# A change to a kernel

A Trainium2 kernel in Tile. Each change is traced through the code before it is run; then its result is given, and at the end why.

## The inputs

From the reference program:

~~~python
D_MODEL = 1024
BATCH = 1
SEQ = 512
DEPTH = 1
CHUNK = 64
MAX_STREAM_CHUNKS = 64
POOL_WINDOWS = (2, 4, 8, 16)
POOL_GROUPS = len(POOL_WINDOWS)
D_POOL = D_MODEL // 2
POOL_GW = D_POOL // POOL_GROUPS
D_CONV = D_MODEL // 2
CONV_WIDTH = 31
N_HEADS = 8
QK_NOPE = 64
QK_ROPE = 32
V_HEAD = 64
Q_LORA = 384
KV_LORA = 256
ROPE_THETA = 10000.0
Q_BLOCK = 128
N_BRANCH = 3
OFF_CONV = D_POOL
OFF_Q = OFF_CONV + 2 * D_CONV
OFF_KV = OFF_Q + Q_LORA
OFF_KR = OFF_KV + KV_LORA
OFF_GATE = OFF_KR + QK_ROPE
D_IN = OFF_GATE + N_BRANCH * D_MODEL
IN_SPLITS = (OFF_CONV, OFF_Q, OFF_KV, OFF_KR, OFF_GATE)
N_EXPERTS = 16
N_GROUPS = 4
EXPERTS_PER_GROUP = N_EXPERTS // N_GROUPS
TOPK_GROUPS = 1
TOP_K = 2
D_EXPERT = 512
MOE_BLOCK = 128
D_PLE = 256
DEEPNORM_ALPHA = (2 * DEPTH) ** 0.25
DEEPNORM_BETA = (8 * DEPTH) ** -0.25
LN_EPS = 1e-5
RMS_EPS = 1e-6
kernel_name = 'hybrid_pool_conv_mla_moe_deepnorm'
~~~

The reference program's inputs, by name, type and shape:

~~~text
x: float32 [1, 512, 1024]
p: float32 [1, 1, 512, 256]
positions: int32 [1, 512]
ln_in_g: float32 [1024]
ln_in_b: float32 [1024]
w_in: float32 [1, 1024, 5280]
b_gate: float32 [1, 3, 1024]
pool_w: float32 [1, 4, 128, 128]
pool_scale: float32 [1, 512]
pool_proj: float32 [1, 512, 1024]
conv_dw: float32 [1, 31, 512]
conv_b: float32 [1, 512]
conv_ln_g: float32 [1, 512]
conv_ln_b: float32 [1, 512]
conv_proj: float32 [1, 512, 1024]
q_norm_g: float32 [1, 384]
w_uq: float32 [1, 384, 768]
kv_norm_g: float32 [1, 256]
w_ukv: float32 [1, 256, 1024]
mla_proj: float32 [1, 512, 1024]
w_out: float32 [1, 1024, 1024]
ln1_g: float32 [1, 1024]
ln1_b: float32 [1, 1024]
w_router: float32 [1024, 16]
router_bias: float32 [16]
exp_w_up: float32 [1, 16, 1024, 1024]
exp_w_down: float32 [1, 16, 512, 1024]
ple_proj: float32 [1, 256, 1024]
ple_gate: float32 [1, 1024, 1024]
ln2_g: float32 [1, 1024]
ln2_b: float32 [1, 1024]
~~~

## The kernel

This version passes the check below. Parts that the changes do not touch are left out, as marked.

~~~python
import itertools
import math
from collections import deque
from contextlib import ExitStack
import concourse.bass as bass
import concourse.tile as tile
from concourse import mybir
from concourse._compat import with_exitstack
from concourse.masks import make_identity
F32 = mybir.dt.float32
F32R = mybir.dt.float32r
BF = mybir.dt.bfloat16
I32 = mybir.dt.int32
AF = mybir.ActivationFunctionType
OP = mybir.AluOpType
AX = mybir.AxisListType
PSUM = bass.MemoryType.PSUM
DRAM = bass.MemoryType.DRAM
P = 128
T = 512
D = 1024
KD = D // P
NT = T // P
NH = 8
E = 16
F = 512
CW = 31
ALPHA = 2.0 ** 0.25
LN_EPS = 1e-5
RMS_EPS = 1e-6
OFF_CONV = 512
OFF_Q = 1536
OFF_GATE = 2208
D_IN = 5280
SCALE = 96 ** -0.5
NEG = -1e30
NU = 13
NV = 10
NR2 = 0
NR3 = 4
NP2 = 3
NP3 = 2
LA = 3
UA = 3
NR = 8
NS = 6
PLE_AT = (1, 3)
def sl(i, n=P):
    return slice(i * n, (i + 1) * n)
@with_exitstack
def trunk_kernel(ctx: ExitStack, tc: tile.TileContext, a, out, dbg=None):
    nc = tc.nc
    dbg = dbg or {}
    def pool(stack, name, side="left", **kw):
        return stack.enter_context(tc.tile_pool(name=name, bufs=1, side=side, reuse_waits="tile", **kw))
    const = pool(ctx, "const")
    small = pool(ctx, "small")
    ring = pool(ctx, "ring")
    psum = pool(ctx, "psum", space=PSUM)
    dram = pool(ctx, "dram", space=DRAM)
    mix, mrg, late, late2 = ExitStack(), ExitStack(), ExitStack(), ExitStack()
    pers = pool(ctx, "pers")
    gen = pool(mix, "gen")
    right = pool(mrg, "right", side="right")
    h_d = dram.tile([T, D], F32, name="h_d")
    h1_d = dram.tile([T, D], F32, name="h1_d")
    mg_d = dram.tile([D, T], F32, name="mg_d")
    th_d = dram.tile([D, T], F32, name="th_d")
    acc_d = dram.tile([T + P, D], F32, name="acc_d")
    def unit(name, shape, dt=F32R):
        return gen.tile([P] + list(shape), dt, name=name, tag="u", bufs=NU)
    def punit(name, shape, dt=F32R):
        return pers.tile([P] + list(shape), dt, name=name, tag="v", bufs=NV)
    def runit(name, shape, dt=F32R):
        return right.tile([P] + list(shape), dt, name=name, tag="r", bufs=NR)
    def wide(name, n=T, dt=F32):
        return gen.tile([P, n], dt, name=name, tag="s", bufs=NS)
    def keep2k(name, n=T, dt=F32):
        return gen.tile([P, n], dt, name=name, tag="zc", bufs=6)
    def tiny(name, n, bufs=3, dt=F32):
        return small.tile([P, n], dt, name=name, bufs=bufs)
    def acc(name):
        return psum.tile([P, 512], F32, name=name, tag="acc", bufs=4)
    def trp(name, dt=F32):
        return psum.tile([P, 512], dt, name=name, tag="tr", bufs=2)
    def rows(v, i0, n):
        return bass.AP(tensor=v.tensor, offset=v.offset + i0 * P, ap=[[P, n], [1, P]])
    def bcast(v, off, n):
        return bass.AP(tensor=v.tensor, offset=v.offset + off, ap=[[0, P], [1, n]])
    def tok(v, tt, n, w):
        return bass.AP(tensor=v.tensor, offset=v.offset + tt * P * w, ap=[[w, P], [1, n]])
    def wsrc(v, off, ld, nk, ncol):
        return bass.AP(tensor=v.tensor, offset=v.offset + off, ap=[[ld, P], [P * ld, nk], [1, ncol]])
    def split(raw, hi, lo, scale=None):
        if scale is None:
            nc.scalar.activation(hi, raw, AF.Copy)
            nc.vector.tensor_tensor(out=lo, in0=raw, in1=hi.bitcast(F32), op=OP.subtract)
        else:
            nc.scalar.activation(hi, raw, AF.Copy, scale=scale)
            nc.vector.scalar_tensor_tensor(out=lo, in0=raw, scalar=scale, in1=hi.bitcast(F32),
                                           op0=OP.mult, op1=OP.subtract)
    def mm3(o, lhs, rhs, first, last):
        nc.tensor.matmul(o, lhs[0], rhs[0], start=first, stop=False)
        nc.tensor.matmul(o, lhs[0], rhs[1], start=False, stop=False)
        nc.tensor.matmul(o, lhs[1], rhs[0], start=False, stop=last)
    ALL = slice(None)
    def pair(hl, *idx):
        return hl[0][idx], hl[1][idx]
    chunks = []
    ready = {}
    def want(key, name, off, ld, nk, ncol, alloc=None, gains=None):
        chunks.append((key, name, off, ld, nk, ncol, alloc, gains))
    raws = []
    emitted = [0]
    def raw_tile(key, shape):
        return gen.tile([P] + shape, F32, name="raw", tag="raw", bufs=3)
    def next_hl(nk, ncol):
        return [ring.tile([P, nk, ncol], F32R, name=n, tag=n, bufs=3) for n in ("whi", "wlo")]
    def emit_raw():
        key, name, off, ld, nk, ncol = chunks[len(raws)][:6]
        raw = raw_tile(key, [nk, ncol])
        nc.sync.dma_start(raw, wsrc(a[name], off, ld, nk, ncol))
        raws.append(raw)
    def emit_chunk():
        i = emitted[0]
        emitted[0] += 1
        key, alloc, gains = chunks[i][0], chunks[i][6], chunks[i][7]
        while len(raws) <= i:
            emit_raw()
        raw = raws[i]
        nk, ncol = raw.shape[1:]
        hl = (alloc or next_hl)(nk, ncol)
        if gains is None:
            split(raw, hl[0], hl[1])
        else:
            for k in range(nk):
                split(raw[:, k, :], hl[0][:, k, :], hl[1][:, k, :], vcol(*gains[k]))
        ready[key] = hl
    def take(key, ahead=2):
        i = next(i for i, c in enumerate(chunks) if c[0] == key)
        while emitted[0] < min(i + 1 + ahead, half_chunks):
            emit_chunk()
        while len(raws) < min(i + 4, half_chunks):
            emit_raw()
        return ready.pop(key)
    def junk(n):
        return gen.tile([P, D], BF, name="jk", tag="fa", bufs=1)[:, :n]
# ... lines 148 to 161 left out
    def layer_norm(x, g, b, parts=1):
        nm, rs = layer_stats(x, D)
        w = D // parts
        nc.vector.scalar_tensor_tensor(out=x[:, :w], in0=x[:, :w], scalar=nm, in1=g[:, :w], op0=OP.add, op1=OP.mult)
        for i in range(parts):
            c = sl(i, w)
            if i:
                nc.vector.scalar_tensor_tensor(out=x[:, c], in0=x[:, c], scalar=nm, in1=g[:, c],
                                               op0=OP.add, op1=OP.mult)
            nc.vector.scalar_tensor_tensor(out=x[:, c], in0=x[:, c], scalar=rs, in1=b[:, c],
                                           op0=OP.mult, op1=OP.add)
    def load_gb(g, b, alloc):
        r = []
        for n, v in (("lng", g), ("lnb", b)):
            t = alloc(n, [D], F32)
            nc.sync.dma_start(t, bcast(v, 0, D))
            r.append(t)
        return r
    def dump(name, tt, src):
        if name in dbg:
            nc.gpsimd.dma_start(dbg[name][sl(tt), :], src)
    xt = []
    def load_x(tt):
        x = punit("xt", [D], F32)
        nc.sync.dma_start(x, tok(a["x"], tt, D, D))
        xt.append(x)
    load_x(0)
    gb_in = load_gb(a["ln_in_g"], a["ln_in_b"], punit)
    for tt in range(1, NT):
        load_x(tt)
    ident = const.tile([P, P], F32, name="ident")
    make_identity(nc, ident)
    mhalf = const.tile([P, 8], F32, name="mhalf")
    nc.vector.memset(mhalf, -0.5)
    warm = small.tile([P, 1], F32, name="warm", bufs=1)
# ... lines 197 to 208 left out
    def want_qkv(hf):
        want(("uq", hf, 0), "w_uq", 384 * hf, 768, 2, 384, gains=[("q_norm_g", 0), ("q_norm_g", 1)])
        want(("uq", hf, 1), "w_uq", 384 * hf + 2 * P * 768, 768, 1, 384, gains=[("q_norm_g", 2)])
        want(("ukv", hf), "w_ukv", 512 * hf, D, 2, 512, gains=[("kv_norm_g", 0), ("kv_norm_g", 1)])
    def want_gates(br, proj):
        for m in range(KD):
            want(("gl", br, m), "w_in", OFF_GATE + br * D + P * m, D_IN, KD, P)
            if proj and m % 2 == 0:
                want(("pj", br, m // 2), proj, P * m, D, 4, 256)
# ... lines 218 to 226 left out
    for n in range(2):
        for q in range(4):
            want(("wo", n, q), "w_out", 2 * q * P * D + 512 * n, D, 2, 512)
    def want_ple(q):
        for j in range(2):
            want(("pg", q, j), "ple_gate", 256 * q + 4 * j * P * D, D, 4, 256)
        want(("pp", q), "ple_proj", 256 * q, D, 2, 256)
    def want_expert(part, e, n):
        nk = 4 if part == "xu" else 2
        for q in range(nk):
            want((part, e, n, q), {"xu": "exp_w_up", "xd": "exp_w_down"}[part],
                 e * 2 * nk * P * D + 2 * q * P * D + 512 * n, D, 2, 512)
    want_ple(0)
    want_ple(1)
    want_expert("xu", 0, 0)
    for e in range(E):
        want_expert("xu", e, 1)
        if e + 1 < E:
            want_expert("xu", e + 1, 0)
        for n in range(2):
            want_expert("xd", e, n)
        if e in PLE_AT:
            want_ple(2 + PLE_AT.index(e))
    def new_T(name, alloc):
        return [[alloc(f"{name}{s}{q}", [2, T]) for q in range(KD // 2)] for s in range(2)]
    def kT_of(hl, k, cols):
        return hl[0][k // 2][:, k % 2, cols], hl[1][k // 2][:, k % 2, cols]
    def transpose_split(src, tt, hl):
        for q in range(4):
            pp = trp("tp")
            for k in range(2):
                nc.tensor.transpose(pp[:, sl(k)], src[:, sl(2 * q + k)], ident)
            split(pp[:, :256].rearrange("p (k c) -> p k c", k=2), hl[0][q][:, :, sl(tt)], hl[1][q][:, :, sl(tt)])
    hT = new_T("hT", unit)
    for tt in range(NT):
# ... lines 262 to 264 left out
        transpose_split(xt[tt], tt, hT)
    def w_in_tile(o, w, cols=ALL):
        for k in range(KD):
            mm3(o[:, cols], pair(w, ALL, k, ALL), kT_of(hT, k, cols), k == 0, k == KD - 1)
# ... lines 269 to 271 left out
    first = {}
    for key in (("ca", 0), ("cg", 0), ("ca", 1)):
        first[key] = (acc("c0"), take(key))
# ... lines 275 to 277 left out
    vr = gen.tile([64, P], F32, name="vr", tag="s", bufs=NS)
# ... lines 279 to 286 left out
    dwr = gen.tile([32, 512], F32, name="dwr", tag="s", bufs=NS)
    nc.sync.dma_start(dwr[:CW, :], bass.AP(tensor=a["conv_dw"].tensor, offset=a["conv_dw"].offset,
                                              ap=[[512, CW], [1, 512]]))
    pos_i = gen.tile([P, NT], I32, name="pos_i", bufs=1)
    nc.sync.dma_start(pos_i, bass.AP(tensor=a["positions"].tensor, offset=a["positions"].offset,
                                       ap=[[1, P], [P, NT]]))
    vec = gen.tile([P, nvec], F32, name="vec", bufs=1)
# ... lines 294 to 296 left out
    vhalf = gen.tile([P, nvec], F32, name="vhalf", bufs=1)
    nc.vector.tensor_scalar(vhalf, vec, 0.5, None, op0=OP.mult)
    dw = gen.tile([P, 4, 32], F32, name="dw", bufs=1)
# ... lines 300 to 304 left out
    def vcol(name, i, half=False):
        c = vo[name] + i
        return (vhalf if half else vec)[:, c:c + 1]
    def conv_tile(key):
        if key in first:
            return first[key][0]
        ps = acc("c1")
        w_in_tile(ps, take(key))
        return ps
    for m in range(4):
        pa = conv_tile(("ca", m))
        pg = conv_tile(("cg", m))
        th = wide("th")
        nc.scalar.activation(th, pg, AF.Tanh, scale=0.5)
# ... lines 319 to 334 left out
    def tap(n):
        for _ in range(n):
            next(tap_it, None)
    def conv_norm():
        nrm = []
        for tt in range(NT):
# ... lines 341 to 362 left out
    def zero_acc(zr):
        nc.gpsimd.memset(zr, 0.0)
        for i in range(NT + 1):
            nc.gpsimd.dma_start(acc_d[sl(i), :].rearrange("p (n c) -> p n c", n=2),
                                zr[:, None, :].to_broadcast([P, 2, 512]))
    zero_acc(wide("zr"))
    posf = gen.tile([P, NT], F32, name="posf", bufs=1)
    nc.vector.tensor_copy(posf, pos_i)
    invf = gen.tile([P, 16], F32, name="invf", bufs=1)
    for j in range(16):
        nc.gpsimd.memset(invf[:, j:j + 1], float(10000.0 ** (-j / 16.0)))
    ang = gen.tile([P, NT, 16], F32, name="ang", bufs=1)
    for tt in range(NT):
        nc.vector.tensor_scalar(ang[:, tt, :], invf, posf[:, tt:tt + 1], None, op0=OP.mult)
    cs = gen.tile([P, 2, NT, 16], F32, name="cs", bufs=1)
# ... lines 378 to 381 left out
    for s, (turn, lag) in enumerate(((0.25, 0.5 * math.pi), (0.0, 0.0))):
        kk = gen.tile([P, NT, 16], F32, name="kk", bufs=2)
        nc.vector.tensor_scalar(kk, ang, 1.0 / (2.0 * math.pi), turn, op0=OP.mult, op1=OP.add)
        nc.vector.tensor_scalar(kk, kk, magic, magic, op0=OP.add, op1=OP.subtract)
        rr = gen.tile([P, NT, 16], F32, name="rr", bufs=2)
# ... lines 387 to 393 left out
    cos2 = gen.tile([P, NT, 2, 16], F32, name="cos2", bufs=1)
    sin2 = gen.tile([P, NT, 2, 16], F32, name="sin2", bufs=1)
# ... lines 396 to 399 left out
    def rope(o, x, tt, n):
        c = cos2[:, tt:tt + 1]
        s = sin2[:, tt:tt + 1]
        if n > 1:
            c = c.to_broadcast([P, n, 2, 16])
            s = s.to_broadcast([P, n, 2, 16])
        ta = gen.tile([P, n, 2, 16], F32, name="ropea", tag=f"ropea{n}", bufs=2)
        tb = gen.tile([P, n, 2, 16], F32, name="ropeb", tag=f"ropeb{n}", bufs=2)
        nc.vector.tensor_tensor(out=ta, in0=x, in1=c, op=OP.mult)
        nc.vector.tensor_tensor(out=tb, in0=x, in1=s, op=OP.mult)
        nc.vector.tensor_tensor(out=o[:, :, 0, :], in0=ta[:, :, 0, :], in1=tb[:, :, 1, :], op=OP.add)
        nc.vector.tensor_tensor(out=o[:, :, 1, :], in0=ta[:, :, 1, :], in1=tb[:, :, 0, :], op=OP.add)
    rcnt = gen.tile([P, 16], F32, name="rcnt", bufs=1)
# ... lines 413 to 418 left out
    krot = gen.tile([P, NT, 1, 2, 16], F32, name="krot", bufs=1)
# ... lines 420 to 440 left out
    def latents_T(tt, latq, latk):
        for k in range(5):
            pp = trp("tl")
            src = latq[:, sl(k)] if k < 3 else latk[:, sl(k - 3)]
            nc.tensor.transpose(pp[:, :P], src, ident)
            split(pp[:, :P], cT[k][:, 0, sl(tt)], cT[k][:, 1, sl(tt)])
    for tt in range(NT):
# ... lines 448 to 470 left out
    def pool_map(g):
        ps = acc("pg")
        mm3(ps, pair(pw, ALL, g, ALL), (mh[0][g // 2][:, g % 2, :], mh[1][g // 2][:, g % 2, :]), True, True)
        split(ps, pm[0][g // 2][:, g % 2, :], pm[1][g // 2][:, g % 2, :], vcol("pool_scale", g))
# ... lines 475 to 505 left out
        def heads_T(tt, qa, ka):
            for src, dst in ((qa, qT), (ka, kT)):
                for j in range(2):
                    pp = trp("tqk")
                    for h in range(2):
                        nc.tensor.transpose(pp[:96, sl(h)], src[:, 2 * j + h, :], ident)
                    split(pp[:96, :256].rearrange("p (h c) -> p h c", h=2), dst[j][0][:96, :, sl(tt)],
                          dst[j][1][:96, :, sl(tt)])
        for tt in range(NT):
# ... lines 515 to 518 left out
    def attend(t, h, qp):
# ... lines 520 to 524 left out
        if j == 0 and qp == 0:
            fas[h // 2] = gen.tile([P, T], F32, name="fa", tag="fa", bufs=1)
        fa = fas[h // 2]
        nk = 2 * qp + 2
        ph = [[gen.tile([P, 2, 256], F32R, name=f"pT{s}", tag="pt", bufs=5) for s in range(2)] for _ in range(qp + 1)]
        for s in range(2):
            nc.gpsimd.memset(ph[qp][s][:, 1, 0:P].bitcast(F32), 0.0)
        for qb in (2 * qp, 2 * qp + 1):
            n = P * (qb + 1)
            nn = max(n, 256)
            ps = psum.tile([P, 512], F32, name="sc", tag="sc", bufs=2)
# ... lines 536 to 555 left out
        po = psum.tile([P, 512], F32, name="po", tag="sc", bufs=2)
# ... lines 557 to 569 left out
    def gate(br, m):
        ps = acc("gl")
        w_in_tile(ps, take(("gl", br, m)))
        th = wide("th")
        nc.scalar.activation(th, ps, AF.Tanh, scale=0.5, bias=vcol("b_gate", br * KD + m, True))
        return th
    wp = {}
    def project(br, m, src, th, part):
        if m % 2 == 0:
            wp[br] = take(("pj", br, m // 2))
        py = acc("y")
        for k in range(4):
            mm3(py, pair(wp[br], ALL, k, sl(m % 2)), (src(0, k), src(1, k)), k == 0, k == 3)
        nc.vector.scalar_tensor_tensor(out=th, in0=th, scalar=1.0, in1=py, op0=OP.add, op1=OP.mult)
        if part:
            pt_ = wide("part")
            nc.gpsimd.dma_start(pt_, mg_d[sl(m), :])
            nc.vector.tensor_tensor(out=th, in0=th, in1=pt_, op=OP.add)
# ... lines 588 to 592 left out
        th = gate(0, m)
# ... lines 594 to 599 left out
        th = gate(1, m)
# ... lines 601 to 604 left out
        th = gate(2, m)
# ... lines 606 to 612 left out
        th = wide("thc")
# ... lines 614 to 616 left out
        nc.scalar.activation(hi, th, AF.Copy, scale=0.5)
# ... lines 618 to 621 left out
    manual.enter_context(tc.manual_schedule())
    resid = pool(ctx, "resid")
    moe = pool(ctx, "moe")
    lateA = pool(late, "lateA")
    res = pool(late2, "res")
    def lunit(name, shape, dt=F32R):
        return lateA.tile([P] + list(shape), dt, name=name, bufs=1)
    def wide(name, n=T, dt=F32):
        return moe.tile([P, n], dt, name=name, tag="s", bufs=3)
    def junk(n):
        return moe.tile([P, D], BF, name="jk", tag="s", bufs=3)[:, :n]
    def rt(n, *s, dt=F32):
        return moe.tile([P] + list(s), dt, name=n, bufs=1)
    raw_slots = deque([(pers, "v", NV)] * NV + [(moe, "mr2", NR2)] * NR2)
    hl_slots = deque([(ring, ("whi", "wlo"), 3)] * 3 + [(res, ("rhi", "rlo"), NP2)] * NP2)
    def raw_tile(key, shape):
        pl, tag, n = raw_slots[0]
        raw_slots.rotate(-1)
        return pl.tile([P] + shape, F32, name="raw", tag=tag, bufs=n)
    def next_hl(nk, ncol):
        pl, tags, n = hl_slots[0]
        hl_slots.rotate(-1)
        return [pl.tile([P, nk, ncol], F32R, name=t, tag=t, bufs=n) for t in tags]
    def prefetch():
        while len(raws) < min(emitted[0] + len(raw_slots), len(chunks)):
            emit_raw()
    def take(key, ahead=None):
        i = next(i for i, c in enumerate(chunks) if c[0] == key)
        while emitted[0] < min(i + 1 + (LA if ahead is None else ahead), len(chunks)):
            emit_chunk()
            prefetch()
        return ready.pop(key)
    def gather(si, xg):
        nc.gpsimd.indirect_dma_start(out=xg, out_offset=None, in_=h1_d[:, :],
                                     in_offset=bass.IndirectOffsetOnAxis(ap=si, axis=0),
                                     bounds_check=T - 1, oob_is_err=False)
        return xg
    def advance(n):
        for _ in range(n):
            emit_chunk()
            prefetch()
    first_raws = emitted[0] + 8
    while len(raws) < first_raws:
        emit_raw()
    h1 = []
    for tt in range(NT):
        h1.append(resid.tile([P, D], F32, name=f"h1{tt}", bufs=1))
        nc.gpsimd.dma_start(h1[tt], h_d[sl(tt), :])
    gb1 = load_gb(a["ln1_g"], a["ln1_b"], lambda n, s_, dt: res.tile([P] + s_, dt, name=n, bufs=1))
    rw = rt("rw", KD, E)
    nc.sync.dma_start(rw, wsrc(a["w_router"], 0, E, KD, E))
    pt = [wide(f"pt{j}").rearrange("p (t c) -> p t c", t=2) for j in range(2)]
    for j in range(2):
        nc.sync.dma_start(pt[j], bass.AP(tensor=a["p"].tensor, offset=a["p"].offset + j * 2 * P * 256,
                                         ap=[[256, P], [P * 256, 2], [1, 256]]))
    rbias = rt("rbias", E)
    nc.sync.dma_start(rbias, bcast(a["router_bias"], 0, E))
    prefetch()
    h1T = [lunit(f"h1T{s_}", [KD, T]) for s_ in range(2)]
    pT = [lunit(f"pT{s_}", [2, T]) for s_ in range(2)]
# ... lines 682 to 696 left out
    def w_out_tiles(n, q, tt, w):
        for k in range(2):
            mm3(ps[n, tt], kT_of(mT, 2 * q + k, sl(tt)), pair(w, ALL, k, ALL), q == 0 and k == 0, q == 3 and k == 1)
    s1 = rt("s1h", NT, 2)
    def w_out_done(n, tt):
        hr = h1[tt][:, sl(n, 512)]
        nc.vector.scalar_tensor_tensor(out=hr, in0=hr, scalar=ALPHA, in1=ps[n, tt], op0=OP.mult, op1=OP.add,
                                       accum_out=s1[:, tt, n:n + 1])
    for tt in range(NT):
        ps[0, tt] = acc("wo")
    for q in range(4):
        w = take(("wo", 0, q))
        for tt in range(NT):
            w_out_tiles(0, q, tt, w)
        if q == 1:
            rwh, rwl = rt("rwh", KD, E, dt=F32R), rt("rwl", KD, E, dt=F32R)
            split(rw, rwh, rwl)
            for k in range(2):
# ... lines 715 to 717 left out
                nc.scalar.activation(pT[0][:, k, :], pp, AF.Copy, scale=0.5)
                nc.vector.scalar_tensor_tensor(out=pT[1][:, k, :], in0=pp, scalar=0.5, in1=pT[0][:, k, :].bitcast(F32),
                                               op0=OP.mult, op1=OP.subtract)
    for tt in range(NT):
        w_out_done(0, tt)
    w2 = [take(("wo", 1, q), 3 - q) for q in range(4)]
    advance(2)
    plg = acc("lg")[:, :NT * E]
    aff = rt("aff", NT, E)
    stats = {}
    def norm_sums(tt):
        w_out_done(1, tt)
        nm = tiny("nm", 1)
        nc.vector.tensor_scalar(nm, s1[:, tt, 0:1], s1[:, tt, 1:2], -1.0 / D, op0=OP.add, op1=OP.mult)
        s2 = tiny("s2", 1)
        nc.scalar.activation(junk(D), h1[tt], AF.Square, bias=nm, accum_out=s2)
        return nm, s2
    def norm_scale(tt, nm, s2):
        nc.vector.scalar_tensor_tensor(out=h1[tt], in0=h1[tt], scalar=nm, in1=gb1[0], op0=OP.add, op1=OP.mult)
        ve = tiny("ve", 1)
        nc.vector.tensor_scalar(ve, s2, 1.0 / D, LN_EPS, op0=OP.mult, op1=OP.add)
        rs = tiny("rs", 1)
        nc.gpsimd.tensor_tensor(out=rs, in0=ve, in1=mhalf[:, :1], op=OP.pow)
        nc.vector.scalar_tensor_tensor(out=h1[tt], in0=h1[tt], scalar=rs, in1=gb1[1], op0=OP.mult, op1=OP.add)
        nc.gpsimd.dma_start(h1_d[sl(tt), :], h1[tt])
        dump("h1", tt, h1[tt])
    def h1_T(tt):
        for q in range(2):
            pp = trp("tp")
            for k in range(4):
                nc.tensor.transpose(pp[:, sl(k)], h1[tt][:, sl(4 * q + k)], ident)
            split(pp.rearrange("p (k c) -> p k c", k=4), h1T[0][:, sl(q, 4), sl(tt)], h1T[1][:, sl(q, 4), sl(tt)])
    def logits(tt):
        for k in range(KD):
            mm3(plg[:, sl(tt, E)], (h1T[0][:, k, sl(tt)], h1T[1][:, k, sl(tt)]), (rwh[:, k, :], rwl[:, k, :]),
                k == 0, k == KD - 1)
    pw_ = {}
    def ple_weights(q):
        for j in range(2):
            pw_[q, j] = take(("pg", q, j), 0)
        pw_[q, 2] = take(("pp", q), 0)
    def ple_mm(q, tt):
        pg = acc("plg")[:, :256]
        for k in range(KD):
            mm3(pg, (h1T[0][:, k, sl(tt)], h1T[1][:, k, sl(tt)]), pair(pw_[q, k // 4], ALL, k % 4, ALL),
                k == 0, k == KD - 1)
        pe = acc("pe")[:, :256]
        for k in range(2):
            mm3(pe, (pT[0][:, k, sl(tt)], pT[1][:, k, sl(tt)]), pair(pw_[q, 2], ALL, k, ALL), k == 0, k == 1)
        th = moe.tile([P, 256], F32, name="eth", bufs=3)
        nc.scalar.activation(th, pg, AF.Tanh, scale=0.5)
        return q, tt, th, pe
    def ple_add(q, tt, th, pe):
        nc.vector.scalar_tensor_tensor(out=th, in0=th, scalar=1.0, in1=pe, op0=OP.add, op1=OP.mult)
        hr = h1[tt][:, sl(q, 256)]
        nc.vector.scalar_tensor_tensor(out=hr, in0=hr, scalar=ALPHA, in1=th, op0=OP.mult, op1=OP.add)
    def w_out_row(tt, qs):
        for q in qs:
            if q == 0:
                ps[1, tt] = psum.tile([P, 512], F32, name="wo", tag="sc", bufs=2)
            w_out_tiles(1, q, tt, w2[q])
# ... lines 779 to 782 left out
    w_out_row(2, range(1))
    h1_T(0)
    norm_scale(1, *n1)
    w_out_row(2, range(1, 4))
    n1 = norm_sums(2)
    logits(0)
    w_out_row(3, range(1))
    h1_T(1)
    norm_scale(2, *n1)
    w_out_row(3, range(1, 4))
    advance(1)
    norm_scale(3, *norm_sums(3))
    mrg.close()
    logits(1)
    ple_weights(0)
    e0 = ple_mm(0, 0)
    h1_T(2)
    ple_add(*e0)
    e0 = ple_mm(0, 1)
    h1_T(3)
    logits(2)
    ple_add(*e0)
    e0 = ple_mm(0, 2)
    ple_weights(1)
    logits(3)
    nc.scalar.activation(aff.rearrange("p t e -> p (t e)"), plg, AF.Tanh, scale=0.5)
    ple_add(*e0)
    e3 = ple_mm(0, 3)
    f0 = ple_mm(1, 0)
    nc.vector.tensor_scalar(aff, aff, 1.0, 0.5, op0=OP.add, op1=OP.mult)
    sel = rt("sel", NT, E)
    nc.vector.tensor_tensor(out=sel, in0=aff, in1=rbias[:, None, :].to_broadcast([P, NT, E]), op=OP.add)
    s4 = sel.rearrange("p t (g e) -> p (t g) e", e=4)
    pr6 = rt("pr6", NT * 4, 6)
# ... lines 817 to 821 left out
    def first_max(v, n, name, o=None):
        mx = rt(name + "m", NT)
        nc.vector.tensor_reduce(out=mx, in_=v, axis=AX.X, op=OP.max)
        if o is None:
            o = rt(name, NT, n)
        nc.vector.tensor_tensor(out=o, in0=v, in1=mx[:, :, None].to_broadcast([P, NT, n]), op=OP.is_equal)
        nc.vector.tensor_tensor(out=o, in0=o, in1=desc[:, None, :n].to_broadcast([P, NT, n]), op=OP.mult)
        nc.vector.tensor_reduce(out=mx, in_=o, axis=AX.X, op=OP.max)
        nc.vector.tensor_tensor(out=o, in0=desc[:, None, :n].to_broadcast([P, NT, n]),
                                in1=mx[:, :, None].to_broadcast([P, NT, n]), op=OP.is_equal)
        return o
    kept = first_max(gs, 4, "keep")
    selm = rt("selm", NT, E)
    sm4 = selm.rearrange("p t (g e) -> p (t g) e", e=4)
    def per_expert(v):
        return v.rearrange("p t g -> p (t g)")[:, :, None].to_broadcast([P, NT * 4, 4])
    nc.vector.tensor_tensor(out=sm4, in0=s4, in1=per_expert(kept), op=OP.mult)
    off = rt("off", NT, 4)
    nc.vector.tensor_scalar(off, kept, 1.0, 1e30, op0=OP.subtract, op1=OP.mult)
    nc.vector.tensor_tensor(out=sm4, in0=sm4, in1=per_expert(off), op=OP.add)
    rv = [rt(f"rv{c}", NT, 3, E) for c in range(2)]
    oh = [rv[c][:, :, 2, :] for c in range(2)]
# ... lines 844 to 846 left out
    first_max(selm2, E, "oh1", oh[1])
# ... lines 848 to 850 left out
    for tt in range(NT):
        o = pps[:, sl(tt, E)]
        for t2 in range(tt + 1):
            nc.tensor.matmul(o, tri if t2 == tt else ones, ohb[:, t2, :], start=t2 == 0, stop=t2 == tt)
    f1 = ple_mm(1, 1)
    wts = rt("wts", NT, 2)
    tmpa = rt("tmpa", NT, E)
    for c in range(2):
        nc.vector.tensor_tensor(out=tmpa, in0=aff, in1=oh[c], op=OP.mult)
        nc.vector.tensor_reduce(out=wts[:, :, c], in_=tmpa, axis=AX.X, op=OP.add)
    wsum = rt("wsum", NT)
# ... lines 862 to 881 left out
    ple_add(*e3)
    ple_add(*f0)
    f2 = ple_mm(1, 2)
    pslot = trp("slot")
    for c in range(2):
        for tt in range(NT):
            nc.tensor.matmul(pslot[:, :48], avs[c][:, tt, :], rv[c][:, tt].rearrange("p a e -> p (a e)"),
                             start=(c == 0 and tt == 0), stop=(c == 1 and tt == NT - 1))
    gidx = rt("gidx", E, dt=I32)
    nc.vector.tensor_scalar(gidx, pslot[:, :E], float(T), None, op0=OP.add)
    sv = rt("sv", 3, E)
    nc.vector.tensor_copy(sv.rearrange("p a e -> p (a e)"), pslot[:, :48])
    sif = rt("sif", E)
    nc.vector.tensor_scalar(sif, sv[:, 2, :], -1.0, 1.0, op0=OP.mult, op1=OP.add)
    nc.vector.scalar_tensor_tensor(out=sif, in0=sif, scalar=trash, in1=sv[:, 0, :], op0=OP.mult, op1=OP.add)
    sidx = rt("sidx", E, dt=I32)
    nc.vector.tensor_scalar(sidx, sif, float(T), None, op0=OP.add)
    xg = moe.tile([P, D], F32, name="xg", bufs=1)
    nc.gpsimd.memset(xg, 0.0)
    gather(gidx[:, 0:1], xg)
    ple_add(*f1)
    f3 = ple_mm(1, 3)
    pcn = trp("cnt")
    for tt in range(NT):
# ... lines 906 to 914 left out
    ple_add(*f2)
    ple_add(*f3)
    def flip(xg):
        xe = [moer.tile([P, KD, P], F32R, name=f"xe{s}", bufs=2) for s in range(2)]
        for q in range(2):
            pp = trp("tx")
            for k in range(4):
                nc.tensor.transpose(pp[:, sl(k)], xg[:, sl(4 * q + k)], ident)
            split(pp.rearrange("p (k c) -> p k c", k=4), xe[0][:, sl(q, 4), :], xe[1][:, sl(q, 4), :])
        return xe
    def up_proj(xe, w_up, up, count):
        for _ in range(count):
            k, n, w = next(w_up)
            mm3(up[n], pair(xe, ALL, k, ALL), w, k == 0, k == KD - 1)
    def glu(up):
        s = wide("s")
        nc.scalar.activation(s, up[0], AF.Silu)
        nc.vector.tensor_tensor(out=s, in0=s, in1=up[1], op=OP.mult)
        return s
    def act_T(s):
        pp = trp("ta")
        for k in range(4):
            nc.tensor.transpose(pp[:, sl(k)], s[:, sl(k)], ident)
        ae = [moer.tile([P, 4, P], F32R, name=f"ae{s_}", bufs=1) for s_ in range(2)]
        split(pp.rearrange("p (k c) -> p k c", k=4), ae[0], ae[1])
        return ae
    def down_proj(ae, w_dn):
        dn = [psum.tile([P, 512], F32, name="dn", tag="sc", bufs=2) for _ in range(2)]
        for k, n, w in w_dn:
            mm3(dn[n], pair(ae, ALL, k, ALL), w, k == 0, k == 3)
        return dn
    def scatter(dn, wt, si):
        yb = moer.tile([P, D], F32, name="yb", bufs=1)
        for n in range(2):
            nc.scalar.activation(yb[:, sl(n, 512)], dn[n], AF.Copy, scale=wt)
        nc.gpsimd.indirect_dma_start(out=acc_d[:, :], out_offset=bass.IndirectOffsetOnAxis(ap=si, axis=0),
                                     in_=yb, in_offset=None, compute_op=OP.add)
    def stream(key, n, first, last, ahead=None):
        for q in range(first, last):
            w = take(key + (n, q), ahead)
            for k in range(2):
                yield 2 * q + k, n, pair(w, ALL, k, ALL)
    def row_stream(v, base, nk):
        for k in range(nk):
            raw = raw_tile(None, [2, 512])
            ix = small.tile([P, 1], I32, name="ix", bufs=4)
            nc.vector.tensor_scalar(ix, base, float(k * P), None, op0=OP.add)
            nc.gpsimd.indirect_dma_start(out=raw.rearrange("p n c -> p (n c)"), out_offset=None,
                                         in_=v.rearrange("l e k n -> (l e k) n"),
                                         in_offset=bass.IndirectOffsetOnAxis(ap=ix, axis=0))
            hl = next_hl(2, 512)
            split(raw, hl[0], hl[1])
            for n in range(2):
                yield k, n, pair(hl, ALL, n, ALL)
    def extra_block(i, cum, cume, eid, lane):
        def st(n, *s, dt=F32):
            return moe.tile([P] + list(s), dt, name=n, tag="x" + n, bufs=1)
# ... lines 972 to 1010 left out
        xg = raw_tile(None, [D])
# ... lines 1012 to 1031 left out
    def final_loads():
        for tt in range(NT):
            nc.gpsimd.dma_start(h1[tt], acc_d[sl(tt), :], accum_op=OP.add)
    late2.close()
    for i in range(NP2):
        hl_slots.remove((res, ("rhi", "rlo"), NP2))
    moer = pool(ctx, "moer", side="right")
    hl_slots.extendleft([(moer, ("xhi", "xlo"), NP3)] * NP3)
    raw_slots.extendleft([(moer, "mr3", NR3)] * NR3)
    def up_part(e, n, first, last):
        if (n, first) == (0, 0):
            ups[e] = [acc("up") for _ in range(2)]
        up_proj(xes[e], stream(("xu", e), n, first, last), ups[e], 2 * (last - first))
    ups, xes = {}, {}
    xes[0] = flip(xg)
    gather(gidx[:, 1:2], xg)
    up_part(0, 0, 0, 4)
    for e in range(E):
        more = e + 1 < E
        if more:
            xes[e + 1] = flip(xg)
        if e + 2 < E:
            gather(gidx[:, e + 2:e + 3], xg)
        up_part(e, 1, 0, 4)
        s = glu(ups[e])
        if more:
            up_part(e + 1, 0, 0, UA)
        ae = act_T(s)
        if more:
            up_part(e + 1, 0, UA, 4)
        dn = down_proj(ae, itertools.chain(stream(("xd", e), 0, 0, 2), stream(("xd", e), 1, 0, 2)))
        if more:
            scatter(dn, sv[:, 1, e:e + 1], sidx[:, e:e + 1])
        if e in PLE_AT:
            q = 2 + PLE_AT.index(e)
            ple_weights(q)
            for tt in range(NT):
                ple_add(*ple_mm(q, tt))
        if e == PLE_AT[1]:
            late.close()
            lateB = pool(ctx, "lateB")
            toks = wide("toks")
            nc.gpsimd.iota(toks, pattern=[[1, T]], base=-T, channel_multiplier=0,
                           allow_small_or_imprecise_dtypes=True)
            last_hit = lateB.tile([P, T], F32R, name="last_hit", bufs=1)
            nc.vector.tensor_scalar(last_hit, toks, sv[:, 0, E - 1:E], None, op0=OP.is_equal)
            gb2 = load_gb(a["ln2_g"], a["ln2_b"], lambda n, s_, dt: lateB.tile([P] + s_, dt, name=n, bufs=1))
    manual.close()
    wl = sv[:, 1, E - 1:E]
    final_loads()
    yl = [lateB.tile([P, 2, 512], F32R, name=f"yl{s_}", bufs=1) for s_ in range(2)]
# ... lines 1083 to 1087 left out
    def final_psum(tt, n):
        if tt < 2:
            return acc("fin")
        if tt == 2:
            return trp("fin")
        return psum.tile([P, 512], F32, name="fin", tag="sc", bufs=2)
# ... lines 1094 to 1113 left out
    def final_scale(tt):
        po, nm, s2 = fst[tt]
        r = h1[tt]
        for n in range(2):
            nc.vector.scalar_tensor_tensor(out=r[:, sl(n, 512)], in0=po[n], scalar=nm, in1=gb2[0][:, sl(n, 512)],
                                           op0=OP.add, op1=OP.mult)
        ve = tiny("ve", 1)
        nc.vector.tensor_scalar(ve, s2[:, 0:1], s2[:, 1:2], 1.0 / D, op0=OP.add, op1=OP.mult)
        nc.vector.tensor_scalar(ve, ve, LN_EPS, None, op0=OP.add)
        rs = tiny("rs", 1)
        nc.gpsimd.tensor_tensor(out=rs, in0=ve, in1=mhalf[:, :1], op=OP.pow)
        return rs
    def final_store(tt, rs):
        for n in range(2):
            hr = h1[tt][:, sl(n, 512)]
            nc.vector.scalar_tensor_tensor(out=hr, in0=hr, scalar=rs, in1=gb2[1][:, sl(n, 512)],
                                           op0=OP.mult, op1=OP.add)
            nc.sync.dma_start(out[sl(tt), sl(n, 512)], hr)
    fst = [final_sum(0), final_sum(1)]
    frs = [final_scale(0)]
    for tt in range(1, NT):
# ... lines 1135 to 1139 left out
_INS = ['x', 'p', 'positions', 'ln_in_g', 'ln_in_b', 'w_in', 'b_gate', 'pool_w', 'pool_scale', 'pool_proj',
# ... lines 1141 to 1143 left out
def kernel(**inputs):
# ... lines 1145 to 1149 left out
    for name in _INS:
        v = np.ascontiguousarray(inputs[name])
        arrays[f"in_{name}_dram"] = v
        aps[name] = nc.dram_tensor(f"in_{name}_dram", v.shape, mybir.dt.from_np(v.dtype), kind="ExternalInput").ap()
    out = nc.dram_tensor("out_0_dram", (1, T, D), F32, kind="ExternalOutput").ap()
# ... lines 1155 to 1159 left out
~~~

## The check

Each version is built for the chip and then run in the instruction-level simulator with its race detector on. The run must end, and the outputs must be finite and agree with the reference within bounds. A version can fail by a data race, a semaphore race, a deadlock, NaN or inf, wrong values, a read of memory that it has not written, or a refusal by the build. The simulator fills memory that was never written with NaN and refuses most reads of bytes that still belong to an earlier tile. Tile gives a tile its slot at its first write; tiles of one tag take their slots in the order in which the code first writes them, while other ready work may be reordered; a deadlock over slots is found when the kernel is built. The race detector takes semaphore waits and drains, with what follows from them, as order. Queue order serves between TensorE's matmuls and transposes, except in the row-tile case below; on another engine it does not order a compute instruction's write after an earlier compute instruction's read, whatever the distance. It also counts as data races, when nothing orders them, two engines on one PSUM bank and 32-partition quadrant, reads included; two matmuls from different row tiles of one tiling mode into one bank and quadrant; and two Pool instructions in which different Q7 cores both read or both write the same 16 partitions, the cores being counted from each operand's start partition. A wait on an engine's compute instruction covers its earlier compute instructions. Most reads of SBUF or PSUM bytes last written under another tensor's name are refused, padding included.

## Change 1, to the kernel above

~~~diff
--- before.py
+++ after.py
@@ -32,18 +32,18 @@
 OFF_Q = 1536
 OFF_GATE = 2208
 D_IN = 5280
+PLO = (0, 240, 502, 764, 1024)
 SCALE = 96 ** -0.5
 NEG = -1e30
 NU = 13
 NV = 10
-NR2 = 0
-NR3 = 4
-NP2 = 3
-NP3 = 2
-LA = 3
-UA = 3
 NR = 8
 NS = 6
+NR2 = 4
+NR3 = 3
+NP2 = 2
+LA = 3
+GB_AT = 11
 PLE_AT = (1, 3)
 def sl(i, n=P):
     return slice(i * n, (i + 1) * n)
@@ -118,8 +118,13 @@
         return [ring.tile([P, nk, ncol], F32R, name=n, tag=n, bufs=3) for n in ("whi", "wlo")]
     def emit_raw():
         key, name, off, ld, nk, ncol = chunks[len(raws)][:6]
-        raw = raw_tile(key, [nk, ncol])
-        nc.sync.dma_start(raw, wsrc(a[name], off, ld, nk, ncol))
+        if key[:2] == ("pg", 0):
+            raw = raw_tile(key, [nk, E + ncol])
+            nc.sync.dma_start(raw[:, :, :E], wsrc(a["w_router"], key[2] * 4 * P * E, E, nk, E))
+            nc.sync.dma_start(raw[:, :, E:], wsrc(a[name], off, ld, nk, ncol))
+        else:
+            raw = raw_tile(key, [nk, ncol])
+            nc.sync.dma_start(raw, wsrc(a[name], off, ld, nk, ncol))
         raws.append(raw)
     def emit_chunk():
         i = emitted[0]
@@ -228,25 +233,33 @@
         for q in range(4):
             want(("wo", n, q), "w_out", 2 * q * P * D + 512 * n, D, 2, 512)
     def want_ple(q):
+        n = PLO[q + 1] - PLO[q]
         for j in range(2):
-            want(("pg", q, j), "ple_gate", 256 * q + 4 * j * P * D, D, 4, 256)
-        want(("pp", q), "ple_proj", 256 * q, D, 2, 256)
+            want(("pg", q, j), "ple_gate", PLO[q] + 4 * j * P * D, D, 4, n)
+        want(("pp", q), "ple_proj", PLO[q], D, 2, n)
     def want_expert(part, e, n):
         nk = 4 if part == "xu" else 2
         for q in range(nk):
             want((part, e, n, q), {"xu": "exp_w_up", "xd": "exp_w_down"}[part],
                  e * 2 * nk * P * D + 2 * q * P * D + 512 * n, D, 2, 512)
+    def want_down(e):
+        for n in range(2):
+            want_expert("xd", e, n)
     want_ple(0)
     want_ple(1)
-    want_expert("xu", 0, 0)
+    for n in range(2):
+        want_expert("xu", 0, n)
     for e in range(E):
-        want_expert("xu", e, 1)
+        if 0 < e < E - 1:
+            want_down(e - 1)
+        if e in PLE_AT:
+            want_ple(2 + PLE_AT.index(e))
         if e + 1 < E:
             want_expert("xu", e + 1, 0)
-        for n in range(2):
-            want_expert("xd", e, n)
-        if e in PLE_AT:
-            want_ple(2 + PLE_AT.index(e))
+            if e + 2 == E:
+                want_down(e)
+            want_expert("xu", e + 1, 1)
+    want_down(E - 1)
     def new_T(name, alloc):
         return [[alloc(f"{name}{s}{q}", [2, T]) for q in range(KD // 2)] for s in range(2)]
     def kT_of(hl, k, cols):
@@ -623,7 +636,6 @@
     resid = pool(ctx, "resid")
     moe = pool(ctx, "moe")
     lateA = pool(late, "lateA")
-    res = pool(late2, "res")
     def lunit(name, shape, dt=F32R):
         return lateA.tile([P] + list(shape), dt, name=name, bufs=1)
     def wide(name, n=T, dt=F32):
@@ -632,44 +644,45 @@
         return moe.tile([P, D], BF, name="jk", tag="s", bufs=3)[:, :n]
     def rt(n, *s, dt=F32):
         return moe.tile([P] + list(s), dt, name=n, bufs=1)
-    raw_slots = deque([(pers, "v", NV)] * NV + [(moe, "mr2", NR2)] * NR2)
-    hl_slots = deque([(ring, ("whi", "wlo"), 3)] * 3 + [(res, ("rhi", "rlo"), NP2)] * NP2)
-    def raw_tile(key, shape):
-        pl, tag, n = raw_slots[0]
+    raw_slots = deque([[pers, "v", NV, -1] for _ in range(NV)] + [[moe, "mr2", NR2, -1] for _ in range(NR2)])
+    hl_slots = deque([(ring, ("whi", "wlo"), 3)] * 3 + [(moe, ("xhi", "xlo"), NP2)] * NP2)
+    held = {"gb": 1}
+    def raw_free():
+        i = raw_slots[0][3]
+        return not held[i] if i in held else i < emitted[0]
+    def raw_tile(owner, shape):
+        slot = raw_slots[0]
         raw_slots.rotate(-1)
-        return pl.tile([P] + shape, F32, name="raw", tag=tag, bufs=n)
+        slot[3] = len(raws) if owner is None or owner not in held else owner
+        return slot[0].tile([P] + shape, F32, name="raw", tag=slot[1], bufs=slot[2])
     def next_hl(nk, ncol):
         pl, tags, n = hl_slots[0]
         hl_slots.rotate(-1)
         return [pl.tile([P, nk, ncol], F32R, name=t, tag=t, bufs=n) for t in tags]
     def prefetch():
-        while len(raws) < min(emitted[0] + len(raw_slots), len(chunks)):
+        while raw_free() and len(raws) < len(chunks):
             emit_raw()
-    def take(key, ahead=None):
+    def take(key, ahead=0):
         i = next(i for i, c in enumerate(chunks) if c[0] == key)
-        while emitted[0] < min(i + 1 + (LA if ahead is None else ahead), len(chunks)):
+        advance(min(i + 1 + ahead, len(chunks)) - emitted[0])
+        return ready.pop(key)
+    def advance(n):
+        for _ in range(n):
             emit_chunk()
             prefetch()
-        return ready.pop(key)
     def gather(si, xg):
         nc.gpsimd.indirect_dma_start(out=xg, out_offset=None, in_=h1_d[:, :],
                                      in_offset=bass.IndirectOffsetOnAxis(ap=si, axis=0),
                                      bounds_check=T - 1, oob_is_err=False)
         return xg
-    def advance(n):
-        for _ in range(n):
-            emit_chunk()
-            prefetch()
-    first_raws = emitted[0] + 8
-    while len(raws) < first_raws:
+    first = emitted[0]
+    while len(raws) < first + GB_AT:
         emit_raw()
     h1 = []
     for tt in range(NT):
         h1.append(resid.tile([P, D], F32, name=f"h1{tt}", bufs=1))
         nc.gpsimd.dma_start(h1[tt], h_d[sl(tt), :])
-    gb1 = load_gb(a["ln1_g"], a["ln1_b"], lambda n, s_, dt: res.tile([P] + s_, dt, name=n, bufs=1))
-    rw = rt("rw", KD, E)
-    nc.sync.dma_start(rw, wsrc(a["w_router"], 0, E, KD, E))
+    gb1 = load_gb(a["ln1_g"], a["ln1_b"], lambda n, s_, dt: raw_tile("gb", s_))
     pt = [wide(f"pt{j}").rearrange("p (t c) -> p t c", t=2) for j in range(2)]
     for j in range(2):
         nc.sync.dma_start(pt[j], bass.AP(tensor=a["p"].tensor, offset=a["p"].offset + j * 2 * P * 256,
@@ -705,12 +718,10 @@
     for tt in range(NT):
         ps[0, tt] = acc("wo")
     for q in range(4):
-        w = take(("wo", 0, q))
+        w = take(("wo", 0, q), LA)
         for tt in range(NT):
             w_out_tiles(0, q, tt, w)
         if q == 1:
-            rwh, rwl = rt("rwh", KD, E, dt=F32R), rt("rwl", KD, E, dt=F32R)
-            split(rw, rwh, rwl)
             for k in range(2):
                 pp = trp("pp")
                 for tt in range(NT):
@@ -720,11 +731,8 @@
                                                op0=OP.mult, op1=OP.subtract)
     for tt in range(NT):
         w_out_done(0, tt)
-    w2 = [take(("wo", 1, q), 3 - q) for q in range(4)]
-    advance(2)
-    plg = acc("lg")[:, :NT * E]
+    w2 = [take(("wo", 1, q), 4 - q) for q in range(4)]
     aff = rt("aff", NT, E)
-    stats = {}
     def norm_sums(tt):
         w_out_done(1, tt)
         nm = tiny("nm", 1)
@@ -747,29 +755,35 @@
             for k in range(4):
                 nc.tensor.transpose(pp[:, sl(k)], h1[tt][:, sl(4 * q + k)], ident)
             split(pp.rearrange("p (k c) -> p k c", k=4), h1T[0][:, sl(q, 4), sl(tt)], h1T[1][:, sl(q, 4), sl(tt)])
-    def logits(tt):
-        for k in range(KD):
-            mm3(plg[:, sl(tt, E)], (h1T[0][:, k, sl(tt)], h1T[1][:, k, sl(tt)]), (rwh[:, k, :], rwl[:, k, :]),
+    pw_ = {}
+    pgs = {}
+    def ple_gate(q, tt, k0=0, k1=KD):
+        n = PLO[q + 1] - PLO[q] + (E if q == 0 else 0)
+        if k0 == 0:
+            pgs[q, tt] = acc("plg")[:, :n]
+        for k in range(k0, k1):
+            if ("pg", q, k // 4) not in pw_:
+                pw_["pg", q, k // 4] = take(("pg", q, k // 4))
+            mm3(pgs[q, tt], (h1T[0][:, k, sl(tt)], h1T[1][:, k, sl(tt)]), pair(pw_["pg", q, k // 4], ALL, k % 4, ALL),
                 k == 0, k == KD - 1)
-    pw_ = {}
-    def ple_weights(q):
-        for j in range(2):
-            pw_[q, j] = take(("pg", q, j), 0)
-        pw_[q, 2] = take(("pp", q), 0)
-    def ple_mm(q, tt):
-        pg = acc("plg")[:, :256]
-        for k in range(KD):
-            mm3(pg, (h1T[0][:, k, sl(tt)], h1T[1][:, k, sl(tt)]), pair(pw_[q, k // 4], ALL, k % 4, ALL),
-                k == 0, k == KD - 1)
-        pe = acc("pe")[:, :256]
+    def ple_mm(q, tt, k0=0):
+        ple_gate(q, tt, k0)
+        n = PLO[q + 1] - PLO[q]
+        pg = pgs[q, tt]
+        if q == 0:
+            nc.scalar.activation(aff[:, tt, :], pg[:, :E], AF.Tanh, scale=0.5)
+            pg = pg[:, E:]
+        th = moe.tile([P, n], F32, name="eth", bufs=3)
+        nc.scalar.activation(th, pg, AF.Tanh, scale=0.5)
+        if ("pp", q) not in pw_:
+            pw_["pp", q] = take(("pp", q))
+        pe = psum.tile([P, 512], F32, name="pe", tag="sc", bufs=2)[:, :n]
         for k in range(2):
-            mm3(pe, (pT[0][:, k, sl(tt)], pT[1][:, k, sl(tt)]), pair(pw_[q, 2], ALL, k, ALL), k == 0, k == 1)
-        th = moe.tile([P, 256], F32, name="eth", bufs=3)
-        nc.scalar.activation(th, pg, AF.Tanh, scale=0.5)
+            mm3(pe, (pT[0][:, k, sl(tt)], pT[1][:, k, sl(tt)]), pair(pw_["pp", q], ALL, k, ALL), k == 0, k == 1)
         return q, tt, th, pe
     def ple_add(q, tt, th, pe):
         nc.vector.scalar_tensor_tensor(out=th, in0=th, scalar=1.0, in1=pe, op0=OP.add, op1=OP.mult)
-        hr = h1[tt][:, sl(q, 256)]
+        hr = h1[tt][:, PLO[q]:PLO[q + 1]]
         nc.vector.scalar_tensor_tensor(out=hr, in0=hr, scalar=ALPHA, in1=th, op0=OP.mult, op1=OP.add)
     def w_out_row(tt, qs):
         for q in qs:
@@ -785,30 +799,26 @@
     norm_scale(1, *n1)
     w_out_row(2, range(1, 4))
     n1 = norm_sums(2)
-    logits(0)
     w_out_row(3, range(1))
     h1_T(1)
     norm_scale(2, *n1)
     w_out_row(3, range(1, 4))
-    advance(1)
+    advance(2)
     norm_scale(3, *norm_sums(3))
+    held["gb"] = 0
     mrg.close()
-    logits(1)
-    ple_weights(0)
+    moer = pool(ctx, "moer", side="right")
+    raw_slots.extendleft([[moer, "mr3", NR3, -1] for _ in range(NR3)])
+    prefetch()
     e0 = ple_mm(0, 0)
     h1_T(2)
+    ple_gate(0, 1, 0, 4)
+    h1_T(3)
+    e1 = ple_mm(0, 1, 4)
     ple_add(*e0)
-    e0 = ple_mm(0, 1)
-    h1_T(3)
-    logits(2)
-    ple_add(*e0)
-    e0 = ple_mm(0, 2)
-    ple_weights(1)
-    logits(3)
-    nc.scalar.activation(aff.rearrange("p t e -> p (t e)"), plg, AF.Tanh, scale=0.5)
-    ple_add(*e0)
+    advance(2)
+    ple_add(*e1)
     e3 = ple_mm(0, 3)
-    f0 = ple_mm(1, 0)
     nc.vector.tensor_scalar(aff, aff, 1.0, 0.5, op0=OP.add, op1=OP.mult)
     sel = rt("sel", NT, E)
     nc.vector.tensor_tensor(out=sel, in0=aff, in1=rbias[:, None, :].to_broadcast([P, NT, E]), op=OP.add)
@@ -831,6 +841,9 @@
                                 in1=mx[:, :, None].to_broadcast([P, NT, n]), op=OP.is_equal)
         return o
     kept = first_max(gs, 4, "keep")
+    ple_add(*e3)
+    e2 = ple_mm(0, 2)
+    advance(1)
     selm = rt("selm", NT, E)
     sm4 = selm.rearrange("p t (g e) -> p (t g) e", e=4)
     def per_expert(v):
@@ -840,10 +853,12 @@
     nc.vector.tensor_scalar(off, kept, 1.0, 1e30, op0=OP.subtract, op1=OP.mult)
     nc.vector.tensor_tensor(out=sm4, in0=sm4, in1=per_expert(off), op=OP.add)
     rv = [rt(f"rv{c}", NT, 3, E) for c in range(2)]
+    f0 = ple_mm(1, 0)
     oh = [rv[c][:, :, 2, :] for c in range(2)]
     first_max(selm, E, "oh0", oh[0])
     selm2 = rt("selm2", NT, E)
     nc.vector.scalar_tensor_tensor(out=selm2, in0=oh[0], scalar=-2e30, in1=selm, op0=OP.mult, op1=OP.add)
+    ple_add(*e2)
     first_max(selm2, E, "oh1", oh[1])
     ohb = rt("ohb", NT, E, dt=BF)
     nc.vector.tensor_tensor(out=ohb, in0=oh[0], in1=oh[1], op=OP.add)
@@ -853,6 +868,7 @@
         for t2 in range(tt + 1):
             nc.tensor.matmul(o, tri if t2 == tt else ones, ohb[:, t2, :], start=t2 == 0, stop=t2 == tt)
     f1 = ple_mm(1, 1)
+    ple_add(*f0)
     wts = rt("wts", NT, 2)
     tmpa = rt("tmpa", NT, E)
     for c in range(2):
@@ -879,9 +895,8 @@
         nc.vector.tensor_tensor(out=av, in0=slotf[:, None, :].to_broadcast([P, NT, P]),
                                 in1=pk_[:, :, c:c + 1].to_broadcast([P, NT, P]), op=OP.is_equal)
         avs.append(av)
-    ple_add(*e3)
-    ple_add(*f0)
-    f2 = ple_mm(1, 2)
+    ple_add(*f1)
+    ple_gate(1, 2, 0, 4)
     pslot = trp("slot")
     for c in range(2):
         for tt in range(NT):
@@ -889,6 +904,11 @@
                              start=(c == 0 and tt == 0), stop=(c == 1 and tt == NT - 1))
     gidx = rt("gidx", E, dt=I32)
     nc.vector.tensor_scalar(gidx, pslot[:, :E], float(T), None, op0=OP.add)
+    xg = moer.tile([P, D], F32, name="xg", bufs=1)
+    nc.gpsimd.memset(xg, 0.0)
+    gather(gidx[:, 0:1], xg)
+    f2 = ple_mm(1, 2, 4)
+    advance(2)
     sv = rt("sv", 3, E)
     nc.vector.tensor_copy(sv.rearrange("p a e -> p (a e)"), pslot[:, :48])
     sif = rt("sif", E)
@@ -896,10 +916,7 @@
     nc.vector.scalar_tensor_tensor(out=sif, in0=sif, scalar=trash, in1=sv[:, 0, :], op0=OP.mult, op1=OP.add)
     sidx = rt("sidx", E, dt=I32)
     nc.vector.tensor_scalar(sidx, sif, float(T), None, op0=OP.add)
-    xg = moe.tile([P, D], F32, name="xg", bufs=1)
-    nc.gpsimd.memset(xg, 0.0)
-    gather(gidx[:, 0:1], xg)
-    ple_add(*f1)
+    ple_add(*f2)
     f3 = ple_mm(1, 3)
     pcn = trp("cnt")
     for tt in range(NT):
@@ -912,10 +929,9 @@
     nc.vector.tensor_reduce(out=nov, in_=over, axis=AX.X, op=OP.add)
     novi = rt("novi", 1, dt=I32)
     nc.vector.tensor_copy(novi, nov)
-    ple_add(*f2)
     ple_add(*f3)
     def flip(xg):
-        xe = [moer.tile([P, KD, P], F32R, name=f"xe{s}", bufs=2) for s in range(2)]
+        xe = [moer.tile([P, KD, P], F32R, name=f"xe{s}", bufs=1) for s in range(2)]
         for q in range(2):
             pp = trp("tx")
             for k in range(4):
@@ -1032,41 +1048,37 @@
     def final_loads():
         for tt in range(NT):
             nc.gpsimd.dma_start(h1[tt], acc_d[sl(tt), :], accum_op=OP.add)
-    late2.close()
-    for i in range(NP2):
-        hl_slots.remove((res, ("rhi", "rlo"), NP2))
-    moer = pool(ctx, "moer", side="right")
-    hl_slots.extendleft([(moer, ("xhi", "xlo"), NP3)] * NP3)
-    raw_slots.extendleft([(moer, "mr3", NR3)] * NR3)
-    def up_part(e, n, first, last):
-        if (n, first) == (0, 0):
+    def up_part(e, n):
+        if n == 0:
             ups[e] = [acc("up") for _ in range(2)]
-        up_proj(xes[e], stream(("xu", e), n, first, last), ups[e], 2 * (last - first))
-    ups, xes = {}, {}
-    xes[0] = flip(xg)
+        up_proj(xe, stream(("xu", e), n, 0, 4, LA), ups[e], KD)
+    def down(ae, e):
+        dn = down_proj(ae, itertools.chain(*[stream(("xd", e), n, 0, 2, LA) for n in range(2)]))
+        if e + 1 < E:
+            scatter(dn, sv[:, 1, e:e + 1], sidx[:, e:e + 1])
+        return dn
+    ups = {}
+    xe = flip(xg)
     gather(gidx[:, 1:2], xg)
-    up_part(0, 0, 0, 4)
+    up_part(0, 0)
+    up_part(0, 1)
     for e in range(E):
-        more = e + 1 < E
-        if more:
-            xes[e + 1] = flip(xg)
+        s = glu(ups[e])
+        if e + 1 < E:
+            xe = flip(xg)
         if e + 2 < E:
             gather(gidx[:, e + 2:e + 3], xg)
-        up_part(e, 1, 0, 4)
-        s = glu(ups[e])
-        if more:
-            up_part(e + 1, 0, 0, UA)
+        if 0 < e < E - 1:
+            down(ae, e - 1)
+        if e in PLE_AT:
+            for tt in range(NT):
+                ple_add(*ple_mm(2 + PLE_AT.index(e), tt))
         ae = act_T(s)
-        if more:
-            up_part(e + 1, 0, UA, 4)
-        dn = down_proj(ae, itertools.chain(stream(("xd", e), 0, 0, 2), stream(("xd", e), 1, 0, 2)))
-        if more:
-            scatter(dn, sv[:, 1, e:e + 1], sidx[:, e:e + 1])
-        if e in PLE_AT:
-            q = 2 + PLE_AT.index(e)
-            ple_weights(q)
-            for tt in range(NT):
-                ple_add(*ple_mm(q, tt))
+        if e + 1 < E:
+            up_part(e + 1, 0)
+            if e + 2 == E:
+                down(ae, e)
+            up_part(e + 1, 1)
         if e == PLE_AT[1]:
             late.close()
             lateB = pool(ctx, "lateB")
@@ -1076,6 +1088,7 @@
             last_hit = lateB.tile([P, T], F32R, name="last_hit", bufs=1)
             nc.vector.tensor_scalar(last_hit, toks, sv[:, 0, E - 1:E], None, op0=OP.is_equal)
             gb2 = load_gb(a["ln2_g"], a["ln2_b"], lambda n, s_, dt: lateB.tile([P] + s_, dt, name=n, bufs=1))
+    dn = down(ae, E - 1)
     manual.close()
     wl = sv[:, 1, E - 1:E]
     final_loads()
~~~

### Trace

1. The diff, hunk by hunk.
- Constants: `PLO = (0, 240, 502, 764, 1024)`, widths 240, 262, 262, 260; `NR2 = 4`, `NR3 = 3`, `NP2 = 2`, `GB_AT = 11`.
- `emit_raw`: chunks ("pg", 0, j) become `[4, 16 + 240]` with the router columns in front.
- `want_ple` and the expert list: new widths, new chunk order.
- Pool `res` goes; raw slots carry an owner; hi/lo slots are 3 in `ring` plus 2 in `moe`; `take` defaults to `ahead=0`.
- `gb1` moves into raw slots under owner "gb"; `rw`, `rwh`, `rwl`, `plg`, `logits` go.
- `ple_gate`/`ple_mm`: `aff` is now written one token tile per call; `pe` moves to PSUM tag "sc" (2 slots); `eth` takes width n.
- Routing section: the calls to `ple_mm` and `ple_add` are reordered; `moer` opens after `mrg.close()`.
- `xg` moves to `moer`; `xe` drops to 1 slot; the expert loop delays `down` by one expert.

2. Who writes `aff` before its first read? `aff = rt("aff", NT, E)` is a `[128, 4, 16]` fp32 tile, 256 bytes per partition. The old single writer, `nc.scalar.activation(aff.rearrange("p t e -> p (t e)"), plg, ...)`, is removed. The only new writer sits in `ple_mm`: `if q == 0: nc.scalar.activation(aff[:, tt, :], pg[:, :E], AF.Tanh, scale=0.5)`. The calls in program order:
- `e0 = ple_mm(0, 0)` writes bytes 0–63.
- `ple_gate(0, 1, 0, 4)` writes PSUM only.
- `e1 = ple_mm(0, 1, 4)` writes bytes 64–127.
- `e0 = ple_mm(0, 2)` stands among the removed lines.
- `e3 = ple_mm(0, 3)` writes bytes 192–255.
- `nc.vector.tensor_scalar(aff, aff, 1.0, 0.5, op0=OP.add, op1=OP.mult)` reads all 256 bytes.

Does another line cover tt = 2? The hunks from `aff = rt(...)` to that read print no memset and no other writer. The four lines left out before `w_out_row(2, range(1))` are unchanged and precede any router logits. The call `e2 = ple_mm(0, 2)` comes later, after `kept = first_max(gs, 4, "keep")`. Dependencies follow traced order, so that write is ordered behind the read, not ahead of it. Bytes 128–191 of `aff` on all 128 partitions are read unwritten on every schedule.

3. Which form does the failure take? `aff` lives in `moe`, opened on the left side after `resid`. Left-side order is const, small, ring, pers, gen, then resid, moe, lateA. The closing of `mix` (pool `gen`) is left out, but `wide`, `junk` and `raw_tile` are redefined off `gen` at this point. `gen` holds 13 units of tag "u" at `[2, 512]` fp32r, 4 KiB each, so 52 KiB, plus tags "s", "zc", "raw" and "pt". `resid` takes 16 KiB. `moe` takes 16 KiB for "mr2", "xhi"/"xlo" at 2 × 2 × 4192 bytes, tag "s" at 6 KiB and `eth` near 3 KiB, about 42 KiB, with the small `rt` tiles on top. With `gen` released, `moe` lies on bytes that `gen` tiles wrote, so the hole in `aff` belongs to an earlier tile and the read is refused. If the read went through, the late write would leave `aff[:, 2, :]` as a bare tanh without the `(x + 1) * 0.5`.

4. Are the merged router operands right? The router load uses offset `key[2] * 4 * P * E`: j = 1 starts at row 512, with `nk = 4` rows of 128 and 16 columns. Both DMAs together fill columns 0–15 and 16–255 of `raw`, so `split` reads written bytes only. `pgs[0, tt]` is 256 wide. For q = 1..3 the matmul outputs are 262, 262 and 260 fp32, inside one 512-column bank, even and starting at column 0. `hr = h1[tt][:, PLO[q]:PLO[q + 1]]` tiles 0–1024 once. The shapes agree.

5. Raw slots. Chunks after `first`: wo 0–7, pg0 8–9, pp0 10, pg1 11–12, pp1 13, xu from 14. The deque has 14 slots. `GB_AT = 11` raws take the ten "v" slots and the first "mr2" slot; `gb1` takes "mr2" slots two and three; `prefetch` gives chunk 11 the fourth. That is 4 live tiles in `bufs=4`. Chunks 12–21 reuse "v" as chunks 0–9 are split, chunk 22 reuses the first "mr2" slot after chunk 10, and then `raw_free` returns `not held["gb"]`, false until `held["gb"] = 0`, placed after `norm_scale(3, ...)`, the last reader of `gb1`. That line closes the suspicion of a slot requested ahead of its last reader. A pg1 raw is 4 × 262 × 4 = 4192 bytes, so tag "v" grows by about 128 bytes × 10.

6. Hi/lo slots, 5 in rotation; chunk i needs chunk i − 5 finished. `take(("wo", 1, q), 4 - q)` emits through chunk 8, so chunks 4–8 are live, exactly 5. `advance(2)` after `w_out_row(3, range(1, 4))` emits 9 and 10 over wo chunks 4 and 5, whose last matmuls were just traced. After `ple_add(*e0)`, `advance(2)` emits 11 and 12 over 6 and 7. `advance(1)` follows `e2 = ple_mm(0, 2)` and puts 13 over chunk 8 (pg0, j = 0), whose last use is in that call. The later `advance(2)` puts 14 and 15 over 9 and 10, long finished. No slot is requested ahead of its last reader here.

7. Tag "sc" with 2 slots and `eth` with 3. The `pe` order is e0, e1, e3, e2, f0, f1, f2, f3. e3 needs e0 added (done), e2 needs e1 (done), f0 needs e3 (`ple_add(*e3)` precedes), f1 needs e2 (added before `oh1`), f2 needs f0, f3 needs f1. Each release is traced before the reuse.

8. Expert loop. e = 0: glu, flip, act_T, up(1). e = 1: `down(ae, 0)` precedes `ae = act_T(s)`, so the single `ae` slot is free in time. e = 14: down(13), act_T, up(15, 0), down(14), up(15, 1). e = 15: act_T, then `down(ae, 15)`. All 16 experts go down once, in the `want` order. `xe` with one slot is rewritten after both halves of up(e). With `LA = 3` a take emits at most i + 3, over chunk i − 2, already consumed. At e = 1 the last xd0 take emits all three PLE chunks; held across four token tiles they leave 2 slots, and no take advances during them. In the loop tag "acc" holds `ups` 2 or one `plg` at a time in traced order. `extra_block` and `final_sum` are partly left out.

9. Space. `res` (8 KiB of gains, 24 KiB of hi/lo) goes; `moe` gains about 33 KiB and loses `xg` and the router tiles. `moer` shrinks to roughly 32 KiB, opened once `right` (8 slots) is closed. The total cannot be formed from the printed lines; the growth looks near neutral.

10. Weighing. The read of `aff[:, 2, :]` ahead of its writer is certain on every schedule and comes before anything in the expert loop. Slot rotation in steps 5–8 closes. A build refusal over space remains a small possibility that would come earlier. Since `moe` most likely overlays released `gen` bytes, the forecast is a refused read at `tensor_scalar(aff, aff, ...)`.

Verdict before the run: it reads memory that it has not written, or goes out of bounds (chance of passing: 2 in 100).

### Result

The version read memory that it had not written, or went out of bounds.

~~~text
RuntimeError: Attempt to read data for sbuf tensor aff_4565 (id: 786) accessed memory that's potentially conflicting with
  - z0_254 (line 79, id: 51)
  - cv1_1155 (line 79, id: 187)
~~~

## Trying a fix

Step 2 found it: the refused tile `aff_4565` (id 786) is read whole while its tt = 2 bytes, 128–191, await `e2 = ple_mm(0, 2)`. `z0_254` (id 51) and `cv1_1155` (id 187), both line 79, are earlier tiles on conflicting bytes. The call must precede the read.

~~~diff
--- before.py
+++ after.py
@@ -820,4 +820,5 @@
     ple_add(*e1)
     e3 = ple_mm(0, 3)
+    e2 = ple_mm(0, 2)
     nc.vector.tensor_scalar(aff, aff, 1.0, 0.5, op0=OP.add, op1=OP.mult)
     sel = rt("sel", NT, E)
@@ -843,5 +844,4 @@
     kept = first_max(gs, 4, "keep")
     ple_add(*e3)
-    e2 = ple_mm(0, 2)
     advance(1)
     selm = rt("selm", NT, E)
~~~

All four token tiles of `aff` are now written before `tensor_scalar` reads it. The `pe` order stays e0, e1, e3, e2: e0 and e1 are already added, so both "sc" slots are free, and f0 still follows `ple_add(*e3)`. `eth` has three slots, and `advance(1)` still follows the last use of chunk 8. No tile grows. The main risk is a fault later in the expert loop or in left-out lines, which the first run never reached. Chance of passing: 85 in 100.

The patched version passed the check.

The run confirms that the patch cures the fault under the check, and that no second fault showed in the expert loop or in the left-out lines on the paths that it ran (the patched version was not run on a chip). No order beyond the need is added: the read has to follow all four slices. Given up is the place that the change gave `e2 = ple_mm(0, 2)`, after `first_max(gs, 4, "keep")`.

## Why change 1 failed

The check's rule decides: most reads of SBUF or PSUM bytes last written under another tensor's name are refused, this one included, whatever later code writes there. The whole-tile read stood in the passing kernel too, where the one activation from `plg` covered all 256 bytes first.

By the code a chip would be harmed (not run): tokens 256–383 would be routed from `sel` values computed from stale bytes of `aff`, and their `wts` would use a bare tanh that missed `(x + 1) * 0.5`.

The trace in hindsight. Step 2 decided it by listing the writers of `aff` and finding none for tt = 2 before the read. Step 3 expected the refusal by supposing that `moe` overlays released `gen` bytes, which rested on the left-out closing of `mix`; the message bears out that earlier tiles had held the bytes. Step 5 is false in "grows by about 128 bytes × 10": 4192 − 4096 = 96 bytes per slot. The chunk numbers of steps 5 and 6 assumed that `first` falls on the first wo chunk, which left-out lines set. The failing version already started its run, so it settled the doubt about space in steps 9 and 10. The trace named no second fault, and the patched version showed none.

To carry over. When one write of a whole tile is split into per-slice writes inside a helper and the calls are reordered, list the slices written before the first whole-tile read and check that every index appears.
